# A change to a kernel

A Trainium2 kernel in raw Bass. Each change is traced through the code before it is run; then its result is given, and at the end why.

## The inputs

From the reference program:

~~~python
D_MODEL = 1024
BATCH = 1
SEQ = 1024
DEPTH = 1
PLE_DIM = 256
EPS = 1e-6
HG_HEADS = 4
HG_DK = 128
HG_DV = 128
HG_WIDTH = HG_HEADS * HG_DK
HG_CHUNK = 64
RET_HEADS = 4
RET_DK = 128
RET_DV = 256
RET_QK_WIDTH = RET_HEADS * RET_DK
RET_V_WIDTH = RET_HEADS * RET_DV
RET_CHUNK = 128
ROPE_BASE = 10000.0
IN_SPLITS = [HG_WIDTH, HG_WIDTH, HG_WIDTH, HG_WIDTH,
             RET_QK_WIDTH, RET_QK_WIDTH, RET_V_WIDTH, RET_V_WIDTH,
             D_MODEL, D_MODEL]
IN_TOTAL = sum(IN_SPLITS)
N_GROUPS = 4
EXPERTS_PER_GROUP = 8
N_EXPERTS = N_GROUPS * EXPERTS_PER_GROUP
TOP_K_IN_GROUP = 2
D_EXPERT = 256
kernel_name = 'hybrid_hgrn2_retention_hmoe_block'
_drawn_inputs = setup_inputs
def setup_inputs(seed: int = 0) -> dict:
    key = jax.random.key(seed)
    ks = jax.random.split(key, 24)
    f32 = jnp.float32
    def nrm(k, shape, fan):
        return jax.random.normal(k, shape, f32) * (fan ** -0.5)
    def gain(k, shape):
        return 1.0 + 0.02 * jax.random.normal(k, shape, f32)
    return {
        'x': jax.random.normal(ks[0], (BATCH, SEQ, D_MODEL), f32),
        'p': jax.random.normal(ks[1], (DEPTH, BATCH, SEQ, PLE_DIM), f32),
        'mix_norm': gain(ks[2], (DEPTH, D_MODEL)),
        'w_in': nrm(ks[3], (DEPTH, D_MODEL, IN_TOTAL), D_MODEL),
        'hg_lb_logits': 0.5 * jax.random.normal(ks[4], (DEPTH + 1, HG_WIDTH), f32),
        'hg_norm': gain(ks[5], (DEPTH, HG_DV)),
        'ret_norm': gain(ks[6], (DEPTH, RET_DV)),
        'w_branch_a': nrm(ks[7], (DEPTH, HG_WIDTH, D_MODEL), HG_WIDTH),
        'w_branch_b': nrm(ks[8], (DEPTH, RET_V_WIDTH, D_MODEL), RET_V_WIDTH),
        'w_out': nrm(ks[9], (DEPTH, D_MODEL, D_MODEL), D_MODEL),
        'ffn_norm': gain(ks[10], (DEPTH, D_MODEL)),
        'w_router_group': nrm(ks[11], (DEPTH, D_MODEL, N_GROUPS), D_MODEL),
        'b_router_group': 0.01 * jax.random.normal(ks[12], (DEPTH, N_GROUPS), f32),
        'w_router_expert': nrm(ks[13], (DEPTH, D_MODEL, N_EXPERTS), D_MODEL),
        'b_router_expert': 0.01 * jax.random.normal(ks[14], (DEPTH, N_EXPERTS), f32),
        'w_expert_gate': nrm(ks[15], (DEPTH, N_EXPERTS, D_MODEL, D_EXPERT), D_MODEL),
        'w_expert_up': nrm(ks[16], (DEPTH, N_EXPERTS, D_MODEL, D_EXPERT), D_MODEL),
        'w_expert_down': nrm(ks[17], (DEPTH, N_EXPERTS, D_EXPERT, D_MODEL), D_EXPERT),
        'ple_norm': gain(ks[18], (DEPTH, D_MODEL)),
        'w_ple_gate': nrm(ks[19], (DEPTH, D_MODEL, D_MODEL), D_MODEL),
        'w_ple_proj': nrm(ks[20], (DEPTH, PLE_DIM, D_MODEL), PLE_DIM),
        'final_norm': gain(ks[21], (D_MODEL,)),
    }
def setup_inputs(seed=0):
    import zlib
    import numpy as np
    out = dict(_drawn_inputs(seed))
    spreads = {}
    factors = {'hg_norm': 10.97,
     'ret_norm': 11.892,
     'b_router_group': 6.343,
     'b_router_expert': 14.468,
     'ple_norm': 64.0,
     'final_norm': 7.563,
     'ffn_norm': 3.167}
    for name, (base, spread) in spreads.items():
        noise = np.random.default_rng([zlib.crc32(name.encode()), seed]).standard_normal(out[name].shape)
        drawn = base * np.exp(spread * noise) if base else spread * noise
        out[name] = __import__('jax').numpy.asarray(drawn.astype(out[name].dtype))
    for name, factor in factors.items():
        out[name] = (out[name] * factor).astype(out[name].dtype)
    return out
~~~

## The kernel

This version passes the check below. Parts that the changes do not touch are left out, as marked.

~~~python
from contextlib import ExitStack
import numpy as np
import concourse.bass as bass
import concourse.mybir as mybir
F32 = mybir.dt.float32
F32R = mybir.dt.float32r
I32 = mybir.dt.int32
ALU = mybir.AluOpType
ACT = mybir.ActivationFunctionType
AX = mybir.AxisListType
P = 128
S = 1024
D = 1024
KT = D // P
TT = S // P
HALF = 512
EPS = 1e-6
HG_HEADS, HG_DK, HG_DV = 4, 128, 128
HG_CHUNK = 64
HG_NC = S // HG_CHUNK
RET_HEADS, RET_DK, RET_DV = 4, 128, 256
HG_W = HG_HEADS * HG_DV
RET_QK = RET_HEADS * RET_DK
RET_V = RET_HEADS * RET_DV
VW = HG_W + RET_V
HEADS = HG_HEADS + RET_HEADS
# ... lines 27 to 37 left out
DE = 256
PAIRS = 2 * S
# ... lines 40 to 54 left out
    def __init__(self, eng, sem, base=0):
        self.eng, self.sem, self.base, self.n = eng, sem, base, 0
# ... lines 57 to 60 left out
    def wait(self, n=None):
# ... lines 62 to 72 left out
def at(i, n):
    return isinstance(i, int) and i == n
# ... lines 75 to 81 left out
class Memory:
# ... lines 83 to 98 left out
    def sem(self, name):
        self.sems.append(self.nc.alloc_semaphore(f"{self.stage}_{name}"))
        return self.sems[-1]
    def block(self):
        return self.ctx.enter_context(self.nc.Block())
def three_passes(nc, out, parts):
    n = len(parts)
    for k, (sh, sl, mh, ml) in enumerate(parts):
# ... lines 107 to 126 left out
    def load(self, sp, i, u, src, kt=KT):
# ... lines 128 to 141 left out
def normalised_values(nc, dram, kept):
    W, BLOCKS, QUARTERS = 512, (HI, RV, RV + 512), 4
    KQ = KT // QUARTERS
    with Memory(nc, "vals") as m:
# ... lines 146 to 154 left out
        sums = m.ps("sums", [P, 4, W])
# ... lines 156 to 159 left out
        step_hi_ok, step_lo_ok = m.sem("step_hi_ok"), m.sem("step_lo_ok")
        summed, mean_ok, rooted, rstd_ok = m.sem("summed"), m.sem("mean_ok"), m.sem("rooted"), m.sem("rstd_ok")
# ... lines 162 to 174 stand in the diff
        @block.sync
        def _(sp):
# ... lines 177 to 195 left out
            for u, src in enumerate(first_weights(dram, "hgrn")):
                sp.dma_start(ring_raw[:, u], src).then_inc(kept["asked"]["hgrn"][u], 16)
            sp.wait_ge(full, TT)
            for n in range(QUARTERS):
                load_w(2, n)
        @block.scalar
        def _(act):
            def weights(b, n):
                act.wait_ge(w_in[n], 16 * (b + 1))
                if b == 2:
                    act.wait_ge(full, TT)
# ... lines 207 to 226 left out
            def store(b, t):
                act.wait_ge(full, group(b, t) + 1)
# ... lines 229 to 261 left out
        @block.vector
        def _(dve):
# ... lines 264 to 268 left out
            def scale(t):
# ... lines 270 to 273 left out
                nc.vector.reciprocal(stat[:, 3, t:t + 1], stat[:, 2, t:t + 1]).then_inc(rstd_ok, 1)
                dve.wait_ge(rstd_ok, t + 1)
# ... lines 276 to 295 left out
            def store(b, t):
                dve.wait_ge(full, group(b, t) + 1)
# ... lines 298 to 326 left out
        @block.tensor
        def _(pe):
# ... lines 329 to 336 left out
            def products(b, t, halfway=None):
# ... lines 338 to 355 left out
                mm.then_inc(full, 1)
# ... lines 357 to 365 left out
def first_weights(dram, stage):
    w_in = dram["w_in"].rearrange("(k p) c -> p k c", p=P)
    cols = {"hgrn": (HF, HQ), "reten": (RQ + P, RK + P), "gate": (HGATE + 2 * P, HGATE + 3 * P)}[stage]
    return [w_in[:, :, c:c + P] for c in cols]
def project_block(nc, pe, ring, kept, i, u, sums, per_done, halves=(0, 1)):
    pe.wait_ge(ring.lo_ok, 2 * i + u + 1)
    for half in halves:
        cols = slice(half * HALF, (half + 1) * HALF)
        mm = three_passes(nc, sums[:, half, :],
                          [(ring.hi[:, u, k, :], ring.lo[:, u, k, :], kept["hT_hi"][:, k, cols],
                            kept["hT_lo"][:, k, cols]) for k in range(KT)])
    if 1 in halves:
        mm.then_inc(per_done, 1)
def hgrn_heads(nc, dram, kept):
# ... lines 380 to 382 left out
    with Memory(nc, "hgrn") as m:
        raw, swapped, copied, swap_ok = kept["raw"], kept["swapped"], kept["copied"], kept["swap_ok"]
        sig_z, sig_minus_z, sig_q = raw[:, 0], raw[:, 1], m.sb("sig_q", [P, S])
        f, q = m.sb("f", [P, S]), m.sb("q", [P, S])
        Q, K, totals = m.sb("q_scaled", [P, 2, S]), m.sb("k_scaled", [P, 2, S]), m.sb("totals", [P, 2, S])
# ... lines 388 to 391 left out
        logits = m.sb("logits", [P, 2, HG_HEADS])
        lb = m.sb("lb", [P, 4, HG_HEADS])
        tick = m.sb("tick", [P, NL + 1])
        ticked = m.sem("ticked")
        sums = kept["sums"]
        pairs = m.ps("pairs", [P, 2, TT, HG_CHUNK])
        turned = [m.ps("turned0", [P, 4, P]), m.ps("turned1", [P, 4, P])]
        consts, bound_d, bound, zeroed = m.sem("consts"), m.sem("bound_d"), m.sem("bound"), m.sem("zeroed")
        projected, sig, f_ok, k_ok = m.sem("projected"), m.sem("sig"), m.sem("f_ok"), m.sem("k_ok")
# ... lines 401 to 404 left out
        out_ok, out_stored = m.sem("out_ok"), m.sem("out_stored")
        ring = Ring(nc, m, KT, P, projected, slots=kept["weight_slots"], asked=kept["asked"]["hgrn"],
                    split=kept["hgrn_split"])
# ... lines 408 to 416 stand in the diff
            if i == HG_HEADS - 1:
                return kv[0][half]
            return sums[:, 1, half].rearrange("p (t v) -> p t v", v=P)
        def total(i, h):
            start = S - 2 * S // h
            return f[:] if h == 1 else totals[:, i % 2, start:start + S // h]
# ... lines 423 to 425 left out
        def halves(t, h):
            v = t.rearrange("p (n two h) -> p n two h", two=2, h=h)
# ... lines 428 to 433 stand in the diff
                ring.load(sp, i, 0, w_in[:, :, HF + i * HG_DK:HF + (i + 1) * HG_DK])
                ring.load(sp, i, 1, w_in[:, :, HQ + i * HG_DK:HQ + (i + 1) * HG_DK])
            ring.load(sp, HG_HEADS, 0, w_in[:, :, RK:RK + RET_DK])
            ring.load(sp, HG_HEADS, 1, w_in[:, :, RQ:RQ + RET_DK])
            ring.ask(sp, 2 * HG_HEADS + 2, first_weights(dram, "reten"), kept["asked"]["reten"])
            exchange_halves(sp, raw, swapped, copied, swap_ok, 0)
        @block.scalar
        def _(act):
# ... lines 442 to 445 left out
            def gates_z(i):
                act.wait_ge(projected, 2 * i + 1)
# ... lines 448 to 456 left out
            def gates_q(i):
                act.wait_ge(projected, 2 * i + 2)
# ... lines 459 to 461 left out
            def retention_hi(u):
                act.wait_ge(kept["asked"]["reten"][u], 16)
                act.wait_ge(projected, 2 * HG_HEADS + u + 1)
                nc.scalar.copy(ring.hi[:, u], ring.raw[:, u]).then_inc(kept["reten_split"][0], 1)
            def retention_copy(u):
                act.wait_ge(projected, 2 * HG_HEADS + u + 1)
# ... lines 468 to 472 left out
            for i in range(HG_HEADS):
                if i + 1 < HG_HEADS:
                    gates_z(i + 1)
                if i + 2 <= HG_HEADS:
                    ring.split_hi(act, i + 2, 0)
                if i + 1 == HG_HEADS:
# ... lines 479 to 483 left out
                if i + 1 < HG_HEADS:
                    gates_q(i + 1)
                if i + 2 <= HG_HEADS:
                    ring.split_hi(act, i + 2, 1)
                if i + 1 == HG_HEADS:
                    retention_copy(1)
                    retention_hi(1)
                for half in range(2):
                    act.wait_ge(out_ok, 2 * i + half + 1)
                    nc.scalar.copy(values[:, 4 * half:4 * half + 4, i * HG_DV:(i + 1) * HG_DV],
# ... lines 494 to 499 stand in the diff
            dve.wait_ge(consts, 32)
            nc.vector.tensor_tensor(lb[:, 0, :], logits[:, 0, :], logits[:, 1, :], ALU.subtract).then_inc(bound_d, 1)
            dve.wait_ge(zeroed, 3)
# ... lines 503 to 530 left out
            def mask(i, n):
# ... lines 532 to 535 left out
                if i and n == 0:
                    dve.wait_ge(out_ok, 2 * i)
                nc.vector.tensor_copy(tick[:, level:level + 1], lb[:, 3, 0:1]).then_inc(ticked, 1)
                nc.vector.copy_predicated(scores[:], bc(masks[:, level, :], 1, TT), pairs[:, n % 2]).then_inc(masked, 1)
            def states(i, g):
# ... lines 541 to 543 left out
                if i and g == 0:
                    dve.wait_ge(out_ok, 2 * i)
# ... lines 546 to 560 left out
            for i in range(HG_HEADS):
# ... lines 562 to 570 left out
                if i + 1 < HG_HEADS:
                    block_totals(i + 1)
                if i + 2 <= HG_HEADS:
# ... lines 574 to 576 left out
                if i + 1 < HG_HEADS:
# ... lines 578 to 580 left out
        @block.tensor
        def _(pe):
            def piece(i, u, n, steps=(0, 1, 2, 3)):
                half, part = PIECES[n]
                if n == 0 and steps[0] == 0:
# ... lines 586 to 590 left out
                    if i >= 2 and u == 0:
                        pe.wait_ge(out_stored, 2 * (i - 1))
# ... lines 593 to 600 left out
                if n == len(PIECES) - 1 and steps[-1] == 3:
                    mm.then_inc(projected, 1)
# ... lines 603 to 640 left out
            def output(i, half):
                if half == 0:
                    if i + 1 < HG_HEADS:
# ... lines 644 to 657 left out
                mm.then_inc(out_ok, 1)
# ... lines 659 to 661 left out
            pe.wait_ge(zeroed, 3)
            for i in range(HG_HEADS):
# ... lines 664 to 692 left out
def retention_heads(nc, dram, kept):
    NC = TT
    with Memory(nc, "reten") as m:
        SUMS = TT // RET_HEADS
# ... lines 697 to 699 left out
        rot = m.sb("rot", [P, 2, S])
        q_in = m.sb("q_in", [P, S])
# ... lines 702 to 704 left out
        cos, sin = m.sb("cos", [P, S]), m.sb("sin", [P, S])
        intra = m.sb("intra", [P, RET_HEADS, P])
        inter = m.sb("inter", [P, RET_HEADS, P])
        to_state = m.sb("to_state", [P, RET_HEADS])
        decay = m.sb("decay", [P, RET_HEADS])
        sums = kept["sums"]
# ... lines 711 to 714 left out
        consts, zeroed = m.sem("consts"), m.sem("zeroed")
        T_bufs = [Board(nc, kept["start"]).pair(f"T_buf{n}", 197 + 2 * n, [P, HALF]) for n in range(4)]
        T_sum, T_hi_ok, T_lo_ok, T_out = m.sem("T_sum"), m.sem("T_hi_ok"), m.sem("T_lo_ok"), [m.sem(f"T_out{n}") for n in range(4)]
        projected = m.sem("projected")
# ... lines 719 to 722 left out
        out_ok, out_stored = m.sem("out_ok"), m.sem("out_stored")
        squared, reduced = m.sem("squared"), m.sem("reduced")
        means, rooted, rstd_ok = m.sem("means"), m.sem("rooted"), kept["rstd_ok"]
        ring = Ring(nc, m, KT, P, projected, slots=kept["weight_slots"], asked=kept["asked"]["reten"],
                    split=kept["reten_split"])
# ... lines 728 to 734 stand in the diff
            parts = [(values[:, t, 0:HG_W], mean[:, t, 0:HG_HEADS], HG_DV) for t in range(SUMS * i, SUMS * i + SUMS)]
            if i:
                col = HG_W + (i - 1) * RET_DV
                parts += [(values[:, 2 * g:2 * g + 2, col:col + RET_DV], mean[:, 2 * g:2 * g + 2, HG_HEADS + i - 1], RET_DV)
                          for g in range(4)]
            return parts
        def T_high(act, i, n):
            at, buf, out = {1: (3, 2, 48 * i), 2: (5, 2, 48 * i + 16), 4: (7, 2, 48 * i + 32), 3: (10, 1, 32 * i + 16)}[n]
            act.wait_ge(T_sum, 10 * i + at)
            if out:
                act.wait_ge(T_out[buf], out)
            if n != 3 and (n != 1 or i):
                act.wait_ge(T_lo_ok, 4 * i + T_ORDER.index(n))
            nc.scalar.copy(T_bufs[buf][1][:], T_bufs[T_AT[n]][0][:]).then_inc(T_hi_ok, 1)
        def T_store(sp, i, n):
            nth, hi_at, lo_at = T_ORDER.index(n), (1 if n == 3 else 2), T_AT[n]
            for part, buf, ready in ((0, hi_at, T_hi_ok), (1, lo_at, T_lo_ok)):
                sp.wait_ge(ready, 4 * i + nth + 1)
                sp.dma_start(dram["quarter_sums"][n - 1, part, :, i, :], T_bufs[buf][1][:].bitcast(F32)).then_inc(T_out[buf], 16)
        T_ORDER = (1, 2, 4, 3)
        T_AT = {1: 0, 2: 1, 4: 3, 3: 0}
        def parts_before(i):
# ... lines 757 to 762 stand in the diff
            T_store(sp, 0, 1)
            T_store(sp, 0, 2)
            def head(i):
# ... lines 766 to 768 left out
                if i + 2 == RET_HEADS:
                    ring.load(sp, i + 1, 0, w_in[:, :, HGATE:HGATE + P])
                    ring.load(sp, i + 1, 1, w_in[:, :, HGATE + P:HGATE + 2 * P])
                if i + 2 < RET_HEADS:
                    ring.load(sp, i + 1, 0, w_in[:, :, RQ + (i + 2) * RET_DK:RQ + (i + 3) * RET_DK])
                    ring.load(sp, i + 1, 1, w_in[:, :, RK + (i + 2) * RET_DK:RK + (i + 3) * RET_DK])
                if i + 1 == RET_HEADS:
                    ring.ask(sp, 2 * RET_HEADS, first_weights(dram, "gate"), kept["asked"]["gate"])
                for n in T_ORDER if i else T_ORDER[2:]:
                    T_store(sp, i, n)
            for i in range(RET_HEADS):
                head(i)
            for buf, stores in enumerate((2, 2, 3, 1)):
                sp.wait_ge(T_out[buf], 16 * stores * RET_HEADS)
        @block.scalar
        def _(act):
            def copies(i, u):
                act.wait_ge(rot_ok, 2 * i)
                act.wait_ge(swap_ok, 32 * i)
                act.wait_ge(projected, 2 * i + u - 1)
                nc.scalar.copy(raw[:, u, :], sums[:, u].rearrange("p a b -> p (a b)")).then_inc(copied, 1)
            def head(i):
# ... lines 791 to 798 left out
                for n, (src, _, _) in enumerate(parts_of(i), parts_before(i)):
                    if n >= 2:
                        act.wait_ge(reduced, n - 1)
                    if n == parts_before(i) + SUMS:
                        act.wait_ge(out_stored, 4 * i)
# ... lines 804 to 810 left out
                for u in range(2):
                    if i + 1 < RET_HEADS:
                        copies(i + 1, u)
                        if i + 2 <= RET_HEADS:
                            ring.split_hi(act, i + 1, u)
                    else:
                        act.wait_ge(kept["asked"]["gate"][u], 16)
                        act.wait_ge(projected, 2 * RET_HEADS - 1 + u)
# ... lines 819 to 821 left out
                            T_high(act, i, n)
                if i + 1 == RET_HEADS:
# ... lines 824 to 829 stand in the diff
            for i in range(RET_HEADS):
                head(i)
# ... lines 832 to 837 stand in the diff
                dve.wait_ge(copied, 2 * i + 2)
                nc.vector.tensor_tensor(rot[:], raw[:], bc(cos[:], 1, 2), ALU.mult).then_inc(parts, 1)
# ... lines 840 to 845 left out
            def head(i):
# ... lines 847 to 865 left out
                def T_low(n):
                    dve.wait_ge(T_hi_ok, 4 * i + T_ORDER.index(n) + 1)
                    buf = T_AT[n]
                    nc.vector.tensor_tensor(T_bufs[buf][1][:], T_bufs[buf][0][:],
                                            T_bufs[1 if n == 3 else 2][1][:].bitcast(F32), ALU.subtract).then_inc(T_lo_ok, 1)
                def T_begin():
                    if i:
                        dve.wait_ge(T_out[0], 32 * i)
                    T_make(3, 0, (B12[0], B11[0], ALU.subtract), (B12[1], ALU.add), (B11[1], ALU.subtract))
                    if i:
                        dve.wait_ge(T_out[1], 32 * i)
                    T_make(5, 1, (B22[0], T_bufs[0][0][:], ALU.subtract), (B22[1], ALU.add))
                def T_middle():
                    T_low(1)
                    if i:
                        dve.wait_ge(T_out[3], 16 * i)
                    T_make(7, 3, (B21[0], T_bufs[1][0][:], ALU.subtract), (B21[1], ALU.add))
                def T_third():
                    if i:
                        T_low(2)
                    dve.wait_ge(T_out[0], 32 * i + 16)
# ... lines 887 to 892 left out
                def reduce():
                    for n, (_, sums_at, width) in enumerate(parts_of(i), parts_before(i)):
# ... lines 895 to 904 left out
                if i:
                    dve.wait_ge(out_ok, 4 * i)
# ... lines 907 to 915 left out
                if i + 1 == RET_HEADS:
                    dve.wait_ge(reduced, parts_before(RET_HEADS))
                    for cols, width in ((slice(0, HG_HEADS), HG_DV), (slice(HG_HEADS, HEADS - 1), RET_DV)):
# ... lines 919 to 922 left out
                if i + 1 < RET_HEADS:
# ... lines 924 to 931 left out
                if i + 1 < RET_HEADS:
                    by_cos(i + 1)
                states(2)
                if i + 1 < RET_HEADS:
                    ring.split_lo(dve, i + 1, 1)
                states(3)
                if i + 1 < RET_HEADS:
                    by_sin(i + 1)
                else:
# ... lines 941 to 945 left out
                    nc.vector.reciprocal(rstd[:, :, 0:HEADS - 1], root[:]).then_inc(rstd_ok, 1)
            for i in range(RET_HEADS):
                head(i)
        @block.tensor
        def _(pe):
            def project(i, u, halves=(0, 1)):
                if 0 in halves:
                    pe.wait_ge(copied, 2 if i == 1 else 2 * i - 1 + u)
                project_block(nc, pe, ring, kept, i - 1, u, sums[:, u], projected, halves)
            def chunk(t, c):
                return t[:, c * P:(c + 1) * P]
            def v_of(i, c):
# ... lines 958 to 963 stand in the diff
                    elif i:
                        pe.wait_ge(out_stored, 4 * i)
# ... lines 966 to 986 left out
                def output(g):
                    if g >= 2 or (i and g == 0):
                        pe.wait_ge(out_stored, 4 * i + g - 1)
# ... lines 990 to 996 left out
                    mm.then_inc(out_ok, 1)
# ... lines 998 to 1003 stand in the diff
                pair(0)
# ... lines 1005 to 1015 left out
                output(1)
# ... lines 1017 to 1023 stand in the diff
    NJ = VW // P
    HG_BLOCKS = HG_W // P
    PLAIN, PARTS, SLOTS_W = 4, 7, 4
    GATED = (NJ - PLAIN) // 2
    COUPLES = GATED + KT
    with Memory(nc, "gate") as m:
        values, y_hi, y_lo, ident = kept["values"], kept["y_hi"], kept["y_lo"], kept["ident"]
        hT_hi, hT_lo = kept["hT_hi"], kept["hT_lo"]
        rstd, rstd_ok = kept["rstd"], kept["rstd_ok"]
        board = Board(nc, kept["start"])
        T_AT = {2: 136, 1: 152, 3: 168, 4: 184}
# ... lines 1035 to 1041 stand in the diff
        hold = kept["hold"]
        staged = kept["staged"]
        product_1, product_5, with_sixth, with_seventh = (hold[:, n] for n in range(4))
        sums = kept["sums"]
        turned = m.ps("turned", [P, 2, TT, P])
        consts = m.sem("consts")
# ... lines 1048 to 1054 stand in the diff
        used, held, combined, table_there = m.sem("used"), m.sem("held"), m.sem("combined"), m.sem("table_there")
        ring = Ring(nc, m, KT, P, projected, slots=kept["weight_slots"], asked=kept["asked"]["gate"],
                    split=kept["gate_split"])
# ... lines 1058 to 1064 stand in the diff
            return HGATE + t * P if t < HG_BLOCKS else RGATE + (t - HG_BLOCKS) * P
        def couple_cols(p):
            if p < GATED:
                return gate_col(PLAIN + 2 * p), gate_col(PLAIN + 2 * p + 1)
# ... lines 1069 to 1081 left out
            return [part[:] for part in T_parts[n]]
        def bank(i):
# ... lines 1084 to 1096 stand in the diff
                sp.wait_ge(silu_ok, PLAIN + 2 * p + 2)
                sp.dma_start(dram["sigs"][p - GATED], staged).then_inc(sig_out, 16)
            def load(p):
                for u, col in enumerate(couple_cols(p)):
                    if p:
                        sp.wait_ge(w_lo_ok, PARTS * (p - 1) + 6 + u)
                    else:
# ... lines 1104 to 1109 stand in the diff
                for part in range(2):
                    sp.dma_start(T_parts[n][part][:].bitcast(F32), dram["quarter_sums"][n - 1, part]).then_inc(T_in[n], 16)
# ... lines 1112 to 1120 left out
        @block.scalar
        def _(act):
# ... lines 1123 to 1125 left out
                nc.scalar.activation(sq[:, g % 2, :].rearrange("p (t c) -> p t c", t=2),
                                     values[:, 2 * g:2 * g + 2, VW - RET_DV:VW], ACT.Square).then_inc(squared, 1)
# ... lines 1128 to 1135 stand in the diff
                if i in (0, 4, 6):
                    act.wait_ge(loaded[i // 6], 16 * p + 16)
# ... lines 1138 to 1141 left out
                else:
                    act.wait_ge(projected, PLAIN - 3 + g // 2)
# ... lines 1144 to 1146 left out
                nc.scalar.copy({0: product_1, 2: product_5}[i], bank(i)).then_inc(held, 1)
            def gates(p, u):
# ... lines 1149 to 1155 stand in the diff
                else:
                    act.wait_ge(y_ok, NJ - 1 + u)
                nc.scalar.activation(staged[:, 2 * u:2 * u + 2], sums[:, u], ACT.Silu if p < GATED else ACT.Sigmoid
                                     ).then_inc(silu_ok, 1)
            def y_high(k):
                act.wait_ge(used, PARTS * (COUPLES - 1) + 2 + k // 4)
# ... lines 1162 to 1168 stand in the diff
                    square(2 * t + 1)
                gate(t + 1)
# ... lines 1171 to 1177 left out
            for p in range(COUPLES):
                last = p + 1 == COUPLES
                if p == GATED:
                    act.wait_ge(rstd_ok, 2)
# ... lines 1182 to 1206 left out
        @block.vector
        def _(dve):
            V = nc.vector
            def scale(t):
# ... lines 1211 to 1216 stand in the diff
                dve.wait_ge(squared, g + 1)
                V.reduce_sum(mean[:, 2 * g:2 * g + 2], sq[:, g % 2, :].rearrange("p (t c) -> p t c", t=2),
                             AX.X).then_inc(reduced, 1)
            def y(t):
                dve.wait_ge(silu_ok, t + 1)
                dve.wait_ge(turned_ok, t + 1)
                gain = hg_gain[:, 0:1] if t < HG_BLOCKS else ret_gain[:, t % 2:t % 2 + 1]
                V.scalar_tensor_tensor(out=block_of(values, t).rearrange("p (h a) b -> p h a b", h=2),
                                       in0=turned[:, t % 2].rearrange("p (h a) b -> p h a b", h=2), scalar=gain,
                                       in1=silu_of(t), op0=ALU.mult, op1=ALU.mult).then_inc(y_ok, 1)
# ... lines 1227 to 1257 left out
                V.tensor_tensor(bank(i), bank(i), with_sixth, ALU.add).then_inc(combined, 1)
            def y_low(k):
# ... lines 1260 to 1265 stand in the diff
                scale(t + 1)
                if t < 2:
# ... lines 1268 to 1272 left out
            scale(PLAIN - 1)
# ... lines 1274 to 1279 left out
            V.reciprocal(rstd[:, :, HEADS - 1], root[:]).then_inc(rstd_ok, 1)
            y(PLAIN - 2)
            low(0, 2)
            low(0, 3)
            for p in range(COUPLES):
                last = p + 1 == COUPLES
                gated = 0 < p <= GATED
                if gated:
                    y(PLAIN - 2 + 2 * p)
                low(p, 4)
                weight_sum(p, 4)
                if p < GATED:
                    scale(PLAIN + 2 * p)
                add_first(p)
                low(p, 5)
                if p <= GATED:
                    y(PLAIN - 1 + 2 * p)
# ... lines 1297 to 1301 left out
                if p < GATED:
                    scale(PLAIN + 1 + 2 * p)
# ... lines 1304 to 1324 left out
        @block.tensor
        def _(pe):
            def turn(t):
                pe.wait_ge(scaled_ok, t + 1)
                if t >= 2:
                    pe.wait_ge(y_ok, t - 1)
# ... lines 1331 to 1333 left out
            def product(p, i):
                g = PARTS * p + i
                pe.wait_ge(w_lo_ok, g + 1)
                if i < 2:
                    pe.wait_ge(silu_ok, PLAIN - 1 + 2 * p + i)
# ... lines 1339 to 1346 left out
                for k in range(KT // 2):
                    nc.tensor.matmul(bank(i), wh[:, k], mh[:, k], start=(i < 4 and k == 0), stop=False, skip_group_check=True)
                    nc.tensor.matmul(bank(i), wh[:, k], ml[:, k], start=False, stop=False, skip_group_check=True)
                    mm = nc.tensor.matmul(bank(i), wl[:, k], mh[:, k], start=False, stop=(k == KT // 2 - 1),
# ... lines 1351 to 1359 stand in the diff
                        turn(PLAIN - 2 + 2 * p + i // 3)
                    product(p, i)
class Board:
    def __init__(self, nc, start):
        self.nc, self.start = nc, start
    def at(self, name, kib, shape, dt=F32):
        return self.nc.alloc_sbuf_tensor_at(f"two_{name}", shape, dt, offset=self.start + int(kib * 1024))
    def pair(self, name, kib, shape):
        return self.at(name + "_raw", kib, shape), self.at(name + "_lo", kib, shape, F32R)
class ExpertRing:
    def __init__(self, nc, m, board):
        self.nc = nc
        self.slots = [board.pair(f"chunk{n}", kib, [P, CHUNK]) for n, kib in enumerate(RAW_AT)]
        self.his = [board.at(f"hi{n}", kib, [P, CHUNK], F32R) for n, kib in enumerate(HI_AT)]
# ... lines 1374 to 1411 left out
def second_part(nc, dram, kept, out):
# ... lines 1413 to 1418 left out
    with Memory(nc, "two") as m:
        board = Board(nc, kept["start"])
# ... lines 1421 to 1428 left out
        sig = board.at("sig", 184, [P, 2, S])
# ... lines 1430 to 1435 left out
        m_hi, (m_raw, m_lo) = board.at("m_hi", 0, [P, KT, S], F32R), board.pair("m", 32, [P, KT, S])
        wo_cols = [(0, 256), (256, 256), (512, 512)]
        wo_raw, wo_lo = zip(*(board.pair(f"wo{n}", kib, [P, KT, c]) for n, (kib, (_, c)) in
                              enumerate(zip((192, 88, 104), wo_cols))))
        wo_hi = [board.at(f"wo{n}_hi", kib, [P, KT, c], F32R) for n, (kib, (_, c)) in enumerate(zip((64, 96, 120), wo_cols))]
# ... lines 1441 to 1458 left out
        e8, e8b, s8 = (board.at(n, 149.1875 + 0.125 * i, [P, 4, N]) for i, n in enumerate(("e8", "e8b", "s8")))
# ... lines 1460 to 1474 left out
        gmax, m1, m2, gsum, gw, p2, den, inv = (board.at(n, 204.34375 + i / 32, [P, T]) for i, n in enumerate(
# ... lines 1476 to 1486 left out
        summed, mean_ok, rooted, rstd_ok = m.sem("summed"), m.sem("mean_ok"), m.sem("rooted"), m.sem("rstd_ok")
# ... lines 1488 to 1496 left out
        silu = board.at("silu", 40, [P, 2, DE])
        hT_hi, hT_lo = board.at("hT2_hi", 42, [P, 2, KD, P], F32R), board.at("hT2_lo", 44, [P, 2, KD, P], F32R)
        zeroed = m.sem("zeroed")
# ... lines 1500 to 1503 left out
        silu_ok, h_ok, h_turned = m.sem("silu_ok"), m.sem("h_ok"), m.sem("h_turned")
        hT_hi_ok, hT_lo_ok, y_ok = m.sem("hT_hi_ok"), m.sem("hT_lo_ok"), m.sem("y_ok")
        owner_ok, over_placed, over_slots_mm = m.sem("owner_ok"), m.sem("over_placed"), m.sem("over_slots_mm")
        over_slots_ok = m.sem("over_slots_ok")
        o = {n: m.sem("over_" + n) for n in ("w_in", "gathered", "x_turned", "w_hi", "w_lo", "xT_hi", "xT_lo", "gu", "silu",
# ... lines 1509 to 1526 left out
        gate = board.at("gate", 0, [P, D])
# ... lines 1528 to 1540 left out
        block = m.block()
# ... lines 1542 to 1562 left out
        def further(eng, n, before, body, after=None):
# ... lines 1564 to 1572 left out
        def _(dve):
# ... lines 1574 to 1606 left out
            V.tensor_tensor(kept["sums"][:, 1, 0], kept["sums"][:, 1, 0], kept["hold"][:, 2], ALU.add).then_inc(last_sum, 1)
# ... lines 1608 to 1638 left out
            def statistics(t, between=None):
# ... lines 1640 to 1645 left out
                V.reciprocal(stat[:, 4, t:t + 1], stat[:, 3, t:t + 1]).then_inc(rstd_ok, 1)
            def logit(t):
                dve.wait_ge(routed, t + 1)
                dve.wait_ge(rstd_ok, t + 1)
# ... lines 1650 to 1759 left out
            V.tensor_scalar(tok[:], dst[:], FAR | (S - 1), None, ALU.bitwise_and).then_inc(slots_ok, 1)
# ... lines 1761 to 1802 left out
            for e in range(EXPERTS):
# ... lines 1804 to 1810 left out
                dve.wait_ge(silu_ok, e + 1)
                V.tensor_tensor(silu[:, e % 2, :], silu[:, e % 2, :], banks[:, 2 + e % 2, DE:2 * DE], ALU.mult).then_inc(h_ok, 1)
# ... lines 1813 to 1871 left out
            def spill(j):
# ... lines 1873 to 1879 left out
                dve.wait_ge(o["silu"], j + 1)
                V.tensor_tensor(silu[:, 0, :], silu[:, 0, :], banks[:, 2, DE:2 * DE], ALU.mult).then_inc(o["h"], 1)
# ... lines 1882 to 1920 left out
            def mix(t):
# ... lines 1922 to 1926 left out
                for half in range(2):
# ... lines 1928 to 1930 left out
                    V.tensor_tensor(gate[:, cols], products, gate[:, cols], ALU.mult).then_inc(mixed, 1)
                    dve.wait_ge(mixed, 4 * t + 2 * half + 1)
                    V.tensor_tensor(x2[:, t, cols], x2[:, t, cols], gate[:, cols], ALU.add).then_inc(mixed, 1)
            def last_mix():
# ... lines 1935 to 1937 left out
                for n, (cols, _, bank, c) in enumerate(LAST_PARTS):
                    width = cols.stop - cols.start
                    dve.wait_ge(gate_ok, 2 * t + n + 1)
                    V.tensor_tensor(gate[:, cols], banks[:, bank, c:c + width], gate[:, cols], ALU.mult).then_inc(mixed, 1)
                    dve.wait_ge(mixed, 4 * t + 2 * n + 1)
                    V.tensor_tensor(x2[:, t, cols], x2[:, t, cols], gate[:, cols], ALU.add).then_inc(mixed, 1)
# ... lines 1944 to 1989 left out
        def _(sp):
# ... lines 1991 to 2002 left out
            sp.dma_start(dram["sigs"][KT - 1], kept["staged"]).then_inc(sig_out, 16)
# ... lines 2004 to 2062 left out
            for t in range(TT + 2):
                if t < TT:
# ... lines 2065 to 2067 left out
                    for k in range(2):
                        sp.dma_start(r[:, u, k, :], dram["results"][k * S + t * P:k * S + (t + 1) * P, :]).then_inc(
# ... lines 2070 to 2081 left out
        def _(act):
# ... lines 2083 to 2094 left out
            A.activation(kept["staged"][:, 2:4], kept["sums"][:, 1], ACT.Sigmoid).then_inc(last_sig, 1)
# ... lines 2096 to 2129 left out
            for t in range(TT):
# ... lines 2131 to 2136 left out
                act.wait_ge(rstd_ok, t + 1)
# ... lines 2138 to 2151 left out
            def store(e):
# ... lines 2153 to 2155 left out
                for half in range(2):
                    A.copy(y[:, e % YS, half * HALF:(half + 1) * HALF], banks[:, 5 + half, :]).then_inc(y_ok, 1)
# ... lines 2158 to 2167 left out
            for e in range(EXPERTS):
# ... lines 2169 to 2179 left out
                A.activation(silu[:, e % 2, :], banks[:, 2 + e % 2, 0:DE], ACT.Silu).then_inc(silu_ok, 1)
# ... lines 2181 to 2207 left out
            def spill(j):
# ... lines 2209 to 2214 left out
                A.activation(silu[:, 0, :], banks[:, 2, 0:DE], ACT.Silu).then_inc(o["silu"], 1)
# ... lines 2216 to 2243 left out
            def gates(t):
                act.wait_ge(rstd3, t + 1)
                for half in range(2):
# ... lines 2247 to 2250 left out
                    A.activation(gate[:, cols], banks[:, 2 + half, :], ACT.Sigmoid, scale=stat[:, 3, t:t + 1]).then_inc(gate_ok, 1)
# ... lines 2252 to 2314 left out
        def _(pool):
            def gather(b, column, sem):
                pool.indirect_dma_start(x[:, b, :], None, dram["rows"], bass.IndirectOffsetOnAxis(ap=column, axis=0),
                                        bounds_check=S - 1, oob_is_err=False).then_inc(sem, 16)
# ... lines 2319 to 2321 left out
            nc.gpsimd.memset(tok[:], FAR).then_inc(zeroed, 1)
            pool.wait_ge(out_full, 16)
            nc.gpsimd.memset(x[:], 0.0).then_inc(zeroed, 1)
            pool.wait_ge(zeroed, 2)
# ... lines 2326 to 2333 left out
            for s in range(EXPERTS + 2):
# ... lines 2335 to 2339 left out
                if 0 <= e:
                    pool.wait_ge(y_ok, 2 * e + 2)
# ... lines 2342 to 2356 left out
        def _(pe):
# ... lines 2358 to 2519 left out
            def last_down(e):
# ... lines 2521 to 2526 left out
                if e:
                    pe.wait_ge(y_ok, 2 * e)
# ... lines 2529 to 2552 left out
            def over_slots():
# ... lines 2554 to 2559 left out
                pe.wait_ge(y_ok, 2 * EXPERTS - 2)
# ... lines 2561 to 2574 left out
            def proj(t):
                if t == 0:
                    pe.wait_ge(f_lo_ok, 4)
                elif t == 1:
                    pe.wait_ge(last_y, 2)
                    pe.wait_ge(y_ok, 2 * EXPERTS - 2)
# ... lines 2581 to 2641 left out
def shape_constants():
# ... lines 2643 to 2649 left out
    angle = np.arange(S, dtype=f32)[None, :] * inv[:, None]
    c["cos"] = np.tile(np.cos(angle), (2, 1)).astype(f32)
    c["sin"] = np.concatenate([-np.sin(angle), np.sin(angle)], axis=0).astype(f32)
    lg = np.log1p(-np.exp2(-5.0 - np.arange(RET_HEADS)))
# ... lines 2654 to 2666 left out
    c["pair_ids"] = (tok + S * np.arange(2)[None, :, None] + 1).astype(f32)
    c["ret_decay"] = np.tile(np.exp(P * lg)[None, :], (P, 1)).astype(f32)
    return c
def build(nc, dram, out):
    dram = dict(dram)
    Memory.sems.clear()
    dram["rows"] = nc.dram_tensor("rows", [S, D], F32, kind="Internal").ap()
# ... lines 2674 to 2676 left out
    with Memory(nc, "kept") as top:
        kept = {"ident": top.sb("ident", [P, P])}
        with Memory(nc, "mix") as mix:
            kept["start"] = nc.sbuf_base
            kept["hT_hi"] = mix.sb("hT_hi", [P, KT, S], F32R)
            kept["hT_lo"] = mix.sb("hT_lo", [P, KT, S], F32R)
            kept["weight_slots"] = Ring.slots(mix, KT, P, "w")
            kept["asked"] = {stage: [mix.sem(f"{stage}_asked{u}") for u in range(2)]
                             for stage in ("hgrn", "reten", "gate")}
            kept["rstd"] = nc.alloc_sbuf_tensor_at("kept_rstd", [P, TT, HEADS], F32, offset=kept["start"] + RSTD_AT * 1024)
            kept["merge_asked"] = [nc.alloc_semaphore(f"merge_asked{u}") for u in range(2)]
            kept["merge_split"] = [nc.alloc_semaphore(f"merge_split_{part}") for part in ("hi", "lo")]
            kept["hold"], kept["staged"] = (Board(nc, kept["start"]).at(name, kib, [P, KT, S])[:, 0:KT // 2, HALF:S]
# ... lines 2690 to 2700 stand in the diff
                    normalised_values(nc, dram, kept)
                    kept["raw"], kept["swapped"] = heads.sb("raw", [P, 2, S]), heads.sb("swapped", [P, 2, S])
                    hgrn_heads(nc, dram, kept)
                    retention_heads(nc, dram, kept)
                kept["y_lo"] = mix.sb("y_lo", [P, TT, VW], F32R)
                kept["y_hi"] = mix.sb("y_hi", [P, VW // P, S], F32R)
# ... lines 2707 to 2709 left out
def layout(x, p, mix_norm, w_in, hg_lb_logits, hg_norm, ret_norm, w_branch_a, w_branch_b, w_out,
# ... lines 2711 to 2714 left out
    def chunks(gate, up, down, finals):
        both = np.stack([gate, up], axis=2).reshape(EXPERTS, 2, KT // 2, P, 2 * DE).transpose(0, 1, 3, 2, 4)
# ... lines 2717 to 2720 left out
    a = {
        "x": x.reshape(S, D), "w_in": w_in[0],
        "w_a": w_branch_a[0], "w_b": w_branch_b[0], "w_out": w_out[0],
        "w_rg": w_router_group[0], "w_re": w_router_expert[0], "b_rg": b_router_group, "b_re": b_router_expert,
        "w_e": chunks(w_expert_gate[0], w_expert_up[0], w_expert_down[0],
                      [w_ple_proj[0], p.reshape(S, PLE).T] + [w_ple_gate[0][2 * P * n:2 * P * (n + 1)] for n in range(KT // 2)]),
# ... lines 2727 to 2729 left out
        "hg_lb_logits": hg_lb_logits.reshape(2, HG_HEADS, P).transpose(2, 0, 1),
# ... lines 2731 to 2733 left out
def kernel(**inputs):
# ... lines 2735 to 2740 left out
    out = nc.dram_tensor("out", (S, D), F32, kind="ExternalOutput").ap()
    build(nc, dram, out)
    result = run_bass_kernel_spmd(nc, [arrays], core_ids=[0])
    return result.results[0]["out"].reshape(1, S, D)
~~~

## The check

Each version is built for the chip and then run in the instruction-level simulator with its race detector on. The run must end, and the outputs must be finite and agree with the reference within bounds. A version can fail by a data race, a semaphore race, a deadlock, NaN or inf, wrong values, a read of memory that it has not written, or a refusal by the build. The simulator fills memory that was never written with NaN and refuses most reads of bytes that still belong to an earlier tile.

## Change 1, to the kernel above

~~~diff
--- before.py
+++ after.py
@@ -162,13 +162,14 @@
         scaled, turned_ok, hT_hi_ok, hT_lo_ok = m.sem("scaled"), m.sem("turned_ok"), m.sem("hT_hi_ok"), m.sem("hT_lo_ok")
         w_hi_ok, w_lo_ok, full = m.sem("w_hi_ok"), m.sem("w_lo_ok"), m.sem("full")
         stored = [m.sem("stored_act"), m.sem("stored_dve")]
-        block = m.block()
+        block = kept["block"]
         def x(t):
             return values[:, t, HG_W:VW]
         def quarter(n):
             return slice(n * KQ, (n + 1) * KQ)
         def group(b, t):
             return b * TT + t
+        kept["vals_full"] = full
         def store_before(eng, g):
             if g >= 4:
                 eng.wait_ge(stored[g % 2], (g - 4) // 2 + 1)
@@ -408,9 +409,10 @@
         values, ident = kept["values"], kept["ident"]
         w_in = dram["w_in"].rearrange("(k p) c -> p k c", p=P)
         SU = 15
+        kept["hgrn_out_ok"], kept["hgrn_stored"] = out_ok, out_stored
         kv = [[pairs[:, n].rearrange("p t c -> p (t c)").rearrange("p (t v) -> p t v", v=P) for n in range(2)],
               [turned[0], turned[1]]]
-        block = m.block()
+        block = kept["block"]
         def z_of(i):
             return sums[:, 1].rearrange("p a b -> p (a b)")
         def outs(i, half):
@@ -428,6 +430,7 @@
             return v[:, :, 0, :], v[:, :, 1, :]
         @block.sync
         def _(sp):
+            sp.wait_ge(kept["vals_full"], 3 * TT)
             sp.dma_start(masks[:], dram["hg_masks"]).then_inc(consts, 16)
             sp.dma_start(logits[:], dram["hg_lb_logits"]).then_inc(consts, 16)
             for i in range(HG_HEADS):
@@ -494,6 +497,7 @@
                                    outs(i, half)).then_inc(out_stored, 1)
         @block.vector
         def _(dve):
+            dve.wait_ge(kept["vals_full"], 3 * TT)
             nc.vector.memset(scores[:], 0.0).then_inc(zeroed, 1)
             nc.vector.memset(state[:, 0, :], 0.0).then_inc(zeroed, 1)
             nc.vector.memset(lb[:, 3, :], 0.0).then_inc(zeroed, 1)
@@ -728,7 +732,8 @@
         values, ident = kept["values"], kept["ident"]
         w_in = dram["w_in"].rearrange("(k p) c -> p k c", p=P)
         SU = NC - 1
-        block = m.block()
+        kept["reten_out_ok"], kept["reten_stored"] = out_ok, out_stored
+        block = kept["block"]
         def outs_of(g):
             return keys_ps[:].rearrange("p a b -> p (a b)").rearrange("p (u v) -> p u v", u=2) if g % 2 else outs[:]
         def parts_of(i):
@@ -757,6 +762,7 @@
             return sum(len(parts_of(n)) for n in range(i))
         @block.sync
         def _(sp):
+            sp.wait_ge(kept["hgrn_out_ok"], 2 * HG_HEADS)
             for tile, name in ((cos, "cos"), (sin, "sin"), (intra, "ret_intra"), (inter, "ret_inter"),
                                (to_state, "ret_to_state"), (decay, "ret_decay")):
                 sp.dma_start(tile[:], dram[name]).then_inc(consts, 16)
@@ -824,6 +830,12 @@
                     act.wait_ge(means, 2)
                     nc.scalar.activation(root[:], mean[:], ACT.Sqrt).then_inc(rooted, 1)
                 for g in range(4):
+                    if i + 1 == RET_HEADS and g == 2:
+                        for buf, stores in enumerate((2, 2, 3, 1)):
+                            act.wait_ge(T_out[buf], 16 * stores * RET_HEADS)
+                        act.wait_ge(projected, 2 * RET_HEADS - 1)
+                        nc.scalar.activation(kept["first_silu"][:], sums[:, 0].rearrange("p a b -> p (a b)"),
+                                             ACT.Silu).then_inc(kept["silu_ok"], 1)
                     act.wait_ge(out_ok, 4 * i + g + 1)
                     nc.scalar.copy(values[:, 2 * g:2 * g + 2, HG_W + i * RET_DV:HG_W + (i + 1) * RET_DV],
                                    outs_of(g)).then_inc(out_stored, 1)
@@ -832,6 +844,7 @@
         @block.vector
         def _(dve):
             to = Steps(dve, T_sum)
+            dve.wait_ge(kept["hgrn_out_ok"], 2 * HG_HEADS)
             nc.vector.memset(state[:, 0, :], 0.0).then_inc(zeroed, 1)
             dve.wait_ge(zeroed, 1)
             def by_cos(i):
@@ -958,6 +971,8 @@
                 return values[:, c, HG_W + i * RET_DV:HG_W + (i + 1) * RET_DV]
             def head(i):
                 def keys(half):
+                    if i == 0 and half == 0:
+                        pe.wait_ge(kept["hgrn_stored"], 2 * HG_HEADS)
                     pe.wait_ge(rot_ok, 2 * i + 2)
                     if half:
                         pe.wait_ge(k_tok_ok, 2 * i + half)
@@ -998,6 +1013,7 @@
                 if i == 0:
                     project(1, 0)
                     project(1, 1, (0,))
+                    pe.wait_ge(zeroed, 1)
                 else:
                     project(i + 1, 0, (0,))
                 keys(0)
@@ -1017,7 +1033,6 @@
                 updates(3)
                 output(2)
                 output(3)
-            pe.wait_ge(zeroed, 1)
             for i in range(RET_HEADS):
                 head(i)
 def gate_heads(nc, dram, kept):
@@ -1035,7 +1050,7 @@
         T_parts = {n: [board.at(f"T{n}_{part}", kib + 8 * j, [P, KT // 2, HALF], F32R) for j, part in enumerate(("hi", "lo"))]
                    for n, kib in T_AT.items()}
         sq = board.at("sq_g", T_AT[4], [P, 2, HALF])
-        silu = board.at("silu_g", 200, [P, S])
+        silu = kept["first_silu"]
         S1 = board.at("S1", 204, [P, KT // 2, P])
         mean, root = board.at("mean_g", 206.25, [P, TT]), board.at("root_g", 206.28125, [P, TT])
         hg_gain, ret_gain = board.at("hg_gain", 206.3125, [P, 1]), board.at("ret_gain", 206.34375, [P, 2])
@@ -1048,7 +1063,7 @@
         squared, reduced = m.sem("squared"), m.sem("reduced")
         means, rooted = m.sem("means"), m.sem("rooted")
         projected, scaled_ok, turned_ok = m.sem("projected"), m.sem("scaled_ok"), m.sem("turned_ok")
-        silu_ok, y_ok = m.sem("silu_ok"), m.sem("y_ok")
+        silu_ok, y_ok = kept["silu_ok"], m.sem("y_ok")
         T_in = {n: m.sem(f"T{n}_in") for n in T_AT}
         loaded = [m.sem(f"couple_in{u}") for u in range(2)]
         w_sums, w_hi_ok, w_lo_ok = m.sem("w_sums"), m.sem("w_hi_ok"), m.sem("w_lo_ok")
@@ -1058,7 +1073,7 @@
         merge_asked, (merge_hi, merge_lo), sig_out = kept["merge_asked"], kept["merge_split"], kept["sig_out"]
         y_hi_ok, y_lo_ok = kept["y_hi_ok"], kept["y_lo_ok"]
         w_in = dram["w_in"].rearrange("(k p) c -> p k c", p=P)
-        block = m.block()
+        block = kept["block"]
         def of_ring(t):
             return (t - 2) // 2, t % 2
         def gate_col(t):
@@ -1084,13 +1099,14 @@
             return {0: sums[:, 0, 0], 4: sums[:, 0, 0], 1: sums[:, 1, 1], 2: sums[:, 0, 1], 5: sums[:, 0, 1],
                     3: sums[:, 1, 0], 6: sums[:, 1, 0]}[i]
         def silu_of(t):
-            if t < PLAIN:
+            if t < PLAIN - 1:
                 return silu[:].rearrange("p (h a b) -> p h a b", h=2, b=P)
             return staged[:, 2 * (t % 2):2 * (t % 2) + 2].rearrange("p h (a b) -> p h a b", b=P)
         def block_of(tile, t):
             return tile[:, :, t * P:(t + 1) * P]
         @block.sync
         def _(sp):
+            sp.wait_ge(kept["hgrn_out_ok"], 2 * HG_HEADS)
             sp.dma_start(hg_gain[:], dram["hg_norm"]).then_inc(consts, 16)
             sp.dma_start(ret_gain[:], dram["ret_norm"]).then_inc(consts, 16)
             def store(p):
@@ -1104,6 +1120,7 @@
                         sp.wait_ge(ring.lo_ok, PLAIN - 3 + u)
                     sp.dma_start(ring.raw[:, u], w_in[:, :, col:col + P]).then_inc(loaded[u], 16)
             load(0)
+            sp.wait_ge(kept["reten_out_ok"], 4 * RET_HEADS)
             for n in T_AT:
                 if n == 4:
                     sp.wait_ge(reduced, 4)
@@ -1128,8 +1145,10 @@
             def gate(t):
                 if t >= 2:
                     act.wait_ge(projected, t - 1)
-                if t:
-                    act.wait_ge(y_ok, t)
+                if t == PLAIN - 1:
+                    nc.scalar.activation(staged[:, 2:4], sums[:, t % 2], ACT.Silu).then_inc(silu_ok, 1)
+                    return
+                act.wait_ge(y_ok, t)
                 nc.scalar.activation(silu[:], sums[:, t % 2].rearrange("p a b -> p (a b)"), ACT.Silu).then_inc(silu_ok, 1)
             def high(p, i):
                 g = PARTS * p + i
@@ -1149,7 +1168,7 @@
                 act.wait_ge(combined, 5 * p + 4 + u)
                 if p < GATED:
                     t = PLAIN + 2 * p + u
-                    if t >= PLAIN + 2:
+                    if t >= PLAIN + 1:
                         act.wait_ge(y_ok, t - 1)
                 elif p > GATED:
                     act.wait_ge(sig_out, 16 * (p - GATED))
@@ -1162,7 +1181,7 @@
                 if k == 0:
                     act.wait_ge(y_ok, NJ)
                 nc.scalar.copy(y_hi[:, k, :].rearrange("p (a b) -> p a b", b=P), block_of(values, k)).then_inc(y_hi_ok, 1)
-            gate(0)
+            act.wait_ge(kept["reten_out_ok"], 4 * RET_HEADS)
             for t in range(PLAIN - 1):
                 if t < 2:
                     square(2 * t)
@@ -1211,6 +1230,7 @@
                 head = t if t < HG_BLOCKS else HG_HEADS + (t - HG_BLOCKS) // 2
                 if head == HEADS - 1:
                     dve.wait_ge(rstd_ok, 2)
+                    dve.wait_ge(kept["reten_stored"], 4 * RET_HEADS)
                 V.tensor_tensor(block_of(values, t), block_of(values, t),
                                 rstd[:, :, head:head + 1].to_broadcast([P, TT, P]), ALU.mult).then_inc(scaled_ok, 1)
             def reduce(g):
@@ -1260,6 +1280,7 @@
                 dve.wait_ge(y_hi_ok, k + 1)
                 V.tensor_tensor(block_of(y_lo, k), block_of(values, k),
                                 y_hi[:, k, :].bitcast(F32).rearrange("p (a b) -> p a b", b=P), ALU.subtract).then_inc(y_lo_ok, 1)
+            dve.wait_ge(rstd_ok, 1)
             scale(0)
             dve.wait_ge(consts, 32)
             for t in range(PLAIN - 2):
@@ -1351,9 +1372,12 @@
                                           skip_group_check=True)
                 mm.then_inc(used, 1)
             for t in range(PLAIN - 2):
+                pe.wait_ge(silu_ok, t + 1)
+                project_block(nc, pe, ring, kept, *of_ring(t + 2), sums[:, t % 2], projected, (0,))
+                if t == 0:
+                    pe.wait_ge(kept["reten_stored"], 4 * RET_HEADS)
                 turn(t)
-                pe.wait_ge(silu_ok, t + 1)
-                project_block(nc, pe, ring, kept, *of_ring(t + 2), sums[:, t % 2], projected)
+                project_block(nc, pe, ring, kept, *of_ring(t + 2), sums[:, t % 2], projected, (1,))
             for p in range(COUPLES):
                 for i in range(PARTS):
                     if p <= GATED and i in (0, 3):
@@ -2690,11 +2714,13 @@
                                             for name, kib in (("hold", 0), ("staged", 32)))
             kept["sig_out"] = nc.alloc_semaphore("sig_out")
             kept["y_hi_ok"], kept["y_lo_ok"] = nc.alloc_semaphore("y_hi_ok"), nc.alloc_semaphore("y_lo_ok")
-            kept["rstd_ok"] = mix.sem("rstd_ok")
+            kept["rstd_ok"], kept["silu_ok"] = mix.sem("rstd_ok"), mix.sem("silu_ok")
+            kept["first_silu"] = Board(nc, kept["start"]).at("silu_g", 200, [P, S])
             kept["copied"], kept["swap_ok"] = mix.sem("copied"), mix.sem("swap_ok")
             for stage in ("hgrn", "reten", "gate"):
                 kept[f"{stage}_split"] = [mix.sem(f"{stage}_split_{part}") for part in ("hi", "lo")]
             with Memory(nc, "front") as front:
+                kept["block"] = front.block()
                 kept["sums"] = front.ps("sums", [P, 2, 2, HALF])
                 with Memory(nc, "heads") as heads:
                     kept["values"] = heads.sb("values", [P, TT, VW])
~~~

### Trace

1. The diff, hunk by hunk.
- Values, hgrn, retention and gate stages: `m.block()` becomes `kept["block"]`, one block entered in `front`. `full`, the two `out_ok` and the two `out_stored` are published under new names.
- hgrn sync and vector: wait `vals_full` 24.
- Retention sync and vector: wait `hgrn_out_ok` 8. PE: waits `hgrn_stored` 8 before `keys(0)` of head 0; the `zeroed` wait moves behind the first projections.
- Retention scalar: at head 3, g == 2, waits all `T_out` and `projected` 7, then writes `first_silu` and increments `silu_ok`.
- Gate: `silu` and `silu_ok` come from `kept`; tile 3 goes to `staged[:, 2:4]`; `gate(0)` goes; the `y_ok` guard in `gates` moves from t >= 6 to t >= 5.
- Gate sync waits `hgrn_out_ok` 8, then `reten_out_ok` 16 before the T loads. Scalar waits `reten_out_ok` 16. Vector waits `rstd_ok` 1, and `reten_stored` 16 for the last head. PE splits the projection into halves around `turn(t)` and waits `reten_stored` 16.
- `build`: `silu_ok`, `first_silu` at 200 KiB, the shared block.

2. Lost barriers, values to hgrn. Values has a 4-bank `sums` and `kept["sums"]` takes the other 4. hgrn's `pairs` (2 x 8 x 64 fp32 = 2 banks) and the two `turned` (1 bank each) therefore reuse the values banks. Could PE write there while the last groups, 22 and 23, are still being evacuated? PE waits `zeroed` 3, incremented by DVE after its own stores. ScalarE's store is the other one: `pairs` products need operands made from `sig_z` and `sig_q`, which ScalarE makes after its stores, its queue being FIFO as the Trainium skill's PSUM page states. The chain closes both.

3. SBUF at that boundary. SP writes `masks` and `logits` over values buffers after `full` 24 (3 blocks x 8). PE has then consumed every split weight. The reader left after `full` is `store`, whose body is left out; the printed `stat` chain ends in `rstd_ok` and precedes `scaled`, ahead of the products. ScalarE's first write of `raw` is behind `projected` 1, later on PE than all products. Nothing printed contradicts this.

4. hgrn to retention. The last outputs (i = 3) are in `kv[0][half]`, that is `pairs`. Retention's own PSUM reuses it. Before `keys(0)` PE only does `project(1, 0)` and `project(1, 1, (0,))`, writing `kept["sums"]`; these wait `copied` 2, so both retention copies have read it. Then `hgrn_stored` 8 covers 4 x 2 evacuations. SP's `cos`, `sin` and DVE's `state` memset wait `hgrn_out_ok` 8. Moving `zeroed` is harmless: projections do not read `state`, and the wait stands before `keys(0)`.

5. `first_silu`, 200 to 204 KiB. The `T_bufs` are at 197, 199, 201, 203, each 2 KiB, so buffers 1, 2 and 3 overlap it. Stores per head: n=1 uses buffers 2,0; n=2 2,1; n=4 2,3; n=3 1,0. Counts are 2, 2, 3, 1, matching the waits at 128, 128, 192, 64. DVE's reads of the high parts precede the low stores through `T_lo_ok`. The memory is free.

6. Does that wait close a cycle? ScalarE at g == 2 needs all stores of head 3. SP stores after `ring.ask(sp, 8, ...)`. ScalarE's own earlier u loop waits `asked["gate"][u]` and `projected` 7 + u, so projected 8 is reached before the g loop. All `T_high` calls precede the g loop. PE's `output(2)` and `output(3)` need `out_stored` 13 and 14, met by g = 0 and 1. No cycle appears. The data is right: `sums[:, 0]` is `project(4, 0)` with column `HGATE`.

7. ScalarE square after ScalarE copy. `square(0)` reads `values[:, 0:2, VW-256:VW]`, written by the same engine at g = 0 of head 3. Queue order alone does not make a same-engine read-after-write safe: the Trainium skill's Vector page reports stale reads, including a ScalarE case. The new wait is on `out_ok`, not on `out_stored`: a hazard? `out_ok` 16 comes from `output(3)`, behind PE's wait `out_stored` 4*3+3-1 = 14. Thus g = 0 and g = 1 have completed, covering `square(0)` and `square(1)`. `square(2)` and `square(3)` come after `gate(1)`, which waits `y_ok` 1; `y(0)` waits `turned_ok` 1, and PE waited `reten_stored` 16 before `turn(0)`. All four are ordered.

8. Gate silu counts. Count 1 is from retention, `gate(1)` gives 2, `gate(2)` 3, `gate(3)` 4. PE t=0: silu 1, project half 0 of tile 2 into `sums[:, 0]`, turn, half 1, projected 1. t=1: silu 2, so `gate(1)` has read `sums[:, 1]`. `gate(1)` waits `y_ok` 1, which needs `turn(0)`, standing before the second half. `gate(1)` needs projected 8 of retention; PE order and `out_ok` 16 give it. Products of p = 0 wait silu 3 and 4, matching `sums[:, 0]` and `sums[:, 1]`.

9. `staged[:, 2:4]`. `staged` is `[:, 0:4, 512:1024]` at 32 KiB, the place of `hT_lo`, k 0 to 3, second half. Does `gate(3)` destroy operands? The final reader by projection is tile 3's half 1; `gate(3)` waits `projected` 2, incremented there. The later products use the quarter sums plus direct quarters. The operand lines are left out, but old `gates(0)` already wrote `staged` before products of p = 1 reused the same operands. T is built from `B12`, and its four sums replace that quarter in the seven-product form. For p = 0 the direct-read selection is the same per i. Shapes are [P, 2, 512] on both sides.

10. Guard on `staged`. Tile 4 writes `staged[:, 0:2]`, with no earlier reader. Tile 5 writes `2:4` and waits `y_ok` 4, i.e. `y(3)`. Tile 6 waits `y_ok` 5. `y(3)` in DVE follows `low(0, 5)` and waits silu 4; PE's `turn(3)` at i = 3 needs `y_ok` 2. No cycle.

11. Gate PSUM and values. `turned` (2 x 8 x 128 fp32 = 4 banks) reuses retention banks: `reten_stored` 16 covers ScalarE readers, and `scaled_ok` 1 follows DVE's last retention work. `scale(0..3)` touch hgrn columns, already squared. The last head is covered by `reten_stored`. `rstd_ok` 1 orders DVE's own reciprocal.

12. T loads. SP has waited every `T_out`, so `quarter_sums` is complete. T2, T1 and T3 cover 136 to 184 KiB after `out_ok` 16. PE operands are finished. One reader may be later: DVE's `reciprocal(... root[:])`, after `states(3)`; `out_ok` does not order it. The placement of `root` and surrounding lines are left out, so this stays possible only. T4 at 184 also waits `reduced` 4. `hg_gain` at 206.31 lies above `T_bufs` (end 205) and waits for hgrn's end.

13. Weighing. Every printed handoff has a wait, and counts 24, 8, 16 match. Sharing a block and the lifetime of semaphores rest on unseen code; the published semaphores are used only after allocation. The riskiest access is ScalarE's `square(1)` on its own fresh copy, closed by `pe.wait_ge(out_stored, 4 * i + g - 1)`. The residual risk is an unseen small tile under the T loads, which would be a data race. The forecast is a pass.

Verdict before the run: it passes the check (chance of passing: 76 in 100).

### Result

The version failed with a data race.

~~~text
RaceCondition: Single-core race (core 0)
WRITE(two_T1_hi_4249) without proper synchronization with prior op READ(reten_root) which is DVE instruction #430, but this WRITE is only synchronized with DVE instructions through #429. The current op is SDMA packets on HWDGE queue of SP (qSPDynamicHW) engines 0,1,2,3,4,5,6,7,8,9,10,11,12,13,14,15 (#96 on engine 0).
Prior Instruction I-3579 : DVE Reciprocal wait:S[reten_rooted]>=1 out=[dt.float32@kept_rstd_49_set:[[64, 128], [8, 8], [1, 7]]] in=[dt.float32@reten_root_set:[[56, 128], [1, 56]]]  update:S[mix_rstd_ok]++1
Current Instruction I-4273 :  SP DMACopy out=[dt.float32@two_T1_hi_4249_set:[[2048, 128], [1, 2048]]] in=[dt.float32@quarter_sums_set:[[2048, 128], [1, 2048]]] queue=qSPDynamicHW mode=Copy oob_is_err=True cce_op=AluOpType.bypass single_packet=False ant_dge_precooked=True  update:S[gate_T1_in]+=16
~~~

## Trying a fix

Step 12 left this open. The write of `two_T1_hi_4249` on the SP queue meets DVE's read of `reten_root`, instruction #430; the load's waits order DVE only through #429. SP's `reten_out_ok` 16 omits that reciprocal; its own increment, `rstd_ok` 1, must be awaited before the T loads.

~~~diff
--- before.py
+++ after.py
@@ -1122,4 +1122,5 @@
             load(0)
             sp.wait_ge(kept["reten_out_ok"], 4 * RET_HEADS)
+            sp.wait_ge(rstd_ok, 1)
             for n in T_AT:
                 if n == 4:
~~~

The reciprocal increments `rstd_ok` when it completes, so all T loads follow its read. The second increment, by the gate's DVE program, comes after that program's own wait for 1 and so cannot race with the new wait. The reciprocal needs only ScalarE's `Sqrt`, before the g loop, and by then SP has issued its retention stores; no cycle appears. A later race hidden by this stop remains the main risk, since small tiles' places are left out. Chance of passing: 77 in 100.

The patched version passed the check.

The run confirms the ordering and the absence of a cycle; the patched version was not run on a chip. The wait cures the fault. T2, loaded first, now waits as well, though the message names only T1. "The reciprocal needs only ScalarE's `Sqrt`" is too narrow: on DVE's queue it also follows `states(3)`. The waits inside `states` are left out, so the absence of a cycle there rests on the run and not on the printed lines. No further place to mend shows in the printed lines.

## Why change 1 failed

An overwrite must be ordered after the last read of its bytes; the message reports a pair without that order. Before the change each stage had its own `m.block()`, whose end most likely held SP back until DVE had finished.

Harm on a chip is unclear (not run). Overwritten roots would give wrong `rstd`. The Trainium skill's DMA page gives about 0.6 µs to HWDGE's first byte: a small delay before the overwrite, not an ordering.

The trace in hindsight. Step 12 reached the pair but left the fault "possible only", because the placement of `root` is not printed. Printed sizes made overlap likely: `hT_hi` and `hT_lo` take 64 KiB, `values` 8 x 1536 x 4 bytes = 48 KiB, `raw` and `swapped` 8 KiB each. With 24 KiB of weight slots (inferred from raw, hi and lo at 8 KiB each), retention's own tiles would likely begin near 152 KiB, while the T parts cover 136 to 200 KiB.

Step 13 is false where it says that every printed handoff has a wait; it contradicts step 12. It also ranked `square(1)` as riskiest, an access that step 7 had closed. Step 11 used `rstd_ok` only for DVE's side and never asked whether SP waits for it, which is the line that the patched version adds.

The recounts in step 5 (2, 2, 3, 1 stores) and step 7 (`out_stored` 14) hold.

To carry over. When separate blocks are merged into one, list every engine's last access to the old stage's tiles and check that each write into reused bytes, by a DMA or by an engine, is ordered after that access, directly or through a chain of waits. A count raised by PE covers only the DVE work that PE had waited for, directly or through a chain of waits.
